# A change to a kernel

A Trainium2 kernel in raw Bass. Each change is traced through the code before it is run; then its result is given, and at the end why.

## The inputs

From the reference program:

~~~python
D_MODEL = 1024
BATCH = 1
SEQ = 1024
DEPTH = 2
N_MIXERS = 3
EPS = 1e-6
NEG_BIG = -1e30
POOL_WINDOWS = (2, 4, 8, 16)
POOL_WIDTH = 2 * D_MODEL
POOL_GROUP = POOL_WIDTH // len(POOL_WINDOWS)
ATT_GROUPS = ((128, 1), (512, 4), (2048, 16))
ATT_HEAD_DIM = 128
ATT_HEADS = D_MODEL // ATT_HEAD_DIM
ATT_WIDTH = ATT_HEADS * ATT_HEAD_DIM
ROPE_DIM = ATT_HEAD_DIM // 4
ROPE_THETA = 500000.0
RET_HEADS = 4
RET_QK_DIM = D_MODEL // RET_HEADS
RET_V_DIM = 2 * D_MODEL // RET_HEADS
RET_QK = RET_HEADS * RET_QK_DIM
RET_V = RET_HEADS * RET_V_DIM
RET_CHUNK = 128
RET_THETA = 10000.0
RET_DECAY_BASE = 5.0
N_POOL_LAYERS = len(range(0, DEPTH, N_MIXERS))
N_ATT_LAYERS = len(range(1, DEPTH, N_MIXERS))
N_RET_LAYERS = len(range(2, DEPTH, N_MIXERS))
kernel_name = "hybrid_pool_dilattn_retention_encoder"
F32 = jnp.float32
_drawn_inputs = setup_inputs
def setup_inputs(seed: int = 0) -> dict:
    key = jax.random.key(seed)
    ks = jax.random.split(key, 20)
    n_g = len(ATT_GROUPS)
    def dense(k, shape, fan_in):
        return jax.random.normal(k, shape, F32) * (fan_in ** -0.5)
    def gain(k, shape):
        return 1.0 + 0.02 * jax.random.normal(k, shape, F32)
    x = jax.random.normal(ks[0], (BATCH, SEQ, D_MODEL), F32)
    pool_norm = gain(ks[1], (N_POOL_LAYERS, D_MODEL))
    pool_w_in = dense(ks[2], (N_POOL_LAYERS, D_MODEL, 2 * POOL_WIDTH), D_MODEL)
    pool_w_group = dense(ks[3], (N_POOL_LAYERS, len(POOL_WINDOWS), POOL_GROUP, POOL_GROUP), POOL_GROUP)
    pool_scale = gain(ks[4], (N_POOL_LAYERS, POOL_WIDTH))
    pool_w_out = dense(ks[5], (N_POOL_LAYERS, POOL_WIDTH, D_MODEL), POOL_WIDTH)
    att_norm = gain(ks[6], (N_ATT_LAYERS, D_MODEL))
    att_w_in = dense(ks[7], (N_ATT_LAYERS, D_MODEL, 3 * n_g * ATT_WIDTH + ATT_WIDTH), D_MODEL)
    att_q_norm = gain(ks[8], (N_ATT_LAYERS, n_g, ATT_HEAD_DIM))
    att_k_norm = gain(ks[9], (N_ATT_LAYERS, n_g, ATT_HEAD_DIM))
    att_w_out = dense(ks[10], (N_ATT_LAYERS, ATT_WIDTH, D_MODEL), ATT_WIDTH)
    ret_norm = gain(ks[11], (N_RET_LAYERS, D_MODEL))
    ret_w_in = dense(ks[12], (N_RET_LAYERS, D_MODEL, 4 * RET_QK + 2 * RET_V), D_MODEL)
    ret_decay = (RET_DECAY_BASE + jnp.arange(RET_HEADS, dtype=F32))[None, None, :] \
        + 0.1 * jax.random.normal(ks[13], (N_RET_LAYERS, 2, RET_HEADS), F32)
    ret_w_out = dense(ks[14], (N_RET_LAYERS, RET_V, D_MODEL), RET_V)
    return {"x": x,
            "pool_norm": pool_norm, "pool_w_in": pool_w_in, "pool_w_group": pool_w_group,
            "pool_scale": pool_scale, "pool_w_out": pool_w_out,
            "att_norm": att_norm, "att_w_in": att_w_in, "att_q_norm": att_q_norm,
            "att_k_norm": att_k_norm, "att_w_out": att_w_out,
            "ret_norm": ret_norm, "ret_w_in": ret_w_in, "ret_decay": ret_decay, "ret_w_out": ret_w_out}
def setup_inputs(seed=0):
    import zlib
    import numpy as np
    out = dict(_drawn_inputs(seed))
    spreads = {}
    factors = {'pool_norm': 3.948,
     'pool_scale': 6.204,
     'att_norm': 8.0,
     'att_q_norm': 8.0,
     'att_k_norm': 8.0}
    for name, (base, spread) in spreads.items():
        noise = np.random.default_rng([zlib.crc32(name.encode()), seed]).standard_normal(out[name].shape)
        drawn = base * np.exp(spread * noise) if base else spread * noise
        out[name] = __import__('jax').numpy.asarray(drawn.astype(out[name].dtype))
    for name, factor in factors.items():
        out[name] = (out[name] * factor).astype(out[name].dtype)
    return out
~~~

## The kernel

This version passes the check below. Parts that the changes do not touch are left out, as marked.

~~~python
from contextlib import ExitStack
import concourse.bass as bass
from concourse import mybir
F32 = mybir.dt.float32
F32R = mybir.dt.float32r
I32 = mybir.dt.int32
ALU = mybir.AluOpType
ACT = mybir.ActivationFunctionType
AX_X = mybir.AxisListType.X
P = 128
EPS = 1e-6
ROPE = 32
SIDE = 64
STRIDE = (1, 4, 8)
RES = STRIDE[-1]
WINDOWS = (2, 4, 8, 16)
PAD = 8
def encoder_program(nc, x, pool_norm, pool_w_in, pool_w_group, pool_scale, pool_w_out, att_norm, att_w_in,
                    att_q_norm, att_k_norm, att_w_out, ident_d, mask0_d, mask1_d, mask2_d, cos_d, sin_d,
                    edge_d, out):
    T, D = x.shape[1], x.shape[2]
    TB, KD = T // P, D // P
    PW = pool_w_out.shape[1]
    NG = len(WINDOWS)
    GB = PW // NG // P
# ... lines 26 to 30 left out
    TPAD = T + SIDE
    KW = T + 2 * SIDE
    NCHUNK = (H // HALF) * NA
    Q, K, V, G, Z = range(5)
    CHUNKS = ((0, 0), (1, 0), (0, 1), (0, 2), (1, 1), (1, 2))
# ... lines 36 to 44 left out
    x1_d = nc.dram_tensor("x1_spill", (T, D), F32, kind="Internal").ap()
    x2_d = nc.dram_tensor("x2_spill", (TB, P, D), F32, kind="Internal").ap()
    u0_d = nc.dram_tensor("u0_spill", (H // HALF, T, HALF * HD), F32, kind="Internal").ap()
    u1_d = nc.dram_tensor("u1_spill", (H // HALF, TB, P, HALF * HD), F32, kind="Internal").ap()
# ... lines 49 to 54 left out
    unit_of = {}
# ... lines 56 to 65 stand in the diff
    for key in PLAIN:
        win_unit(*key)
    NPLAIN = len(units)
    for kind, g, h in COUPLES:
        win_unit(kind, g, 2 * h)
        win_unit(kind, g, 2 * h + 1)
    LATER = len(units)
# ... lines 73 to 85 left out
    for c, part in PARTS:
        half, g = CHUNKS[c]
        for i in range(4):
            if part == Z:
                add(("A", c, part, i), cols(w_out1, 0, D, half * HALF + i, 1), 1, D)
            else:
# ... lines 92 to 104 stand in the diff
        return NPLAIN + NPROD * n + i
    ctx = ExitStack()
    with ctx:
        def sb(name, shape, dt, stack=ctx):
            return stack.enter_context(nc.sbuf_tensor(name, shape, dt))
        sems = {}
        def sem(name):
            if name not in sems:
                sems[name] = ctx.enter_context(nc.semaphore(name))
            return sems[name]
        lead = sb("lead", [P, 24], F32)
# ... lines 116 to 122 stand in the diff
        with ExitStack() as spare:
            spare.enter_context(nc.sbuf_tensor("row0", [P, TPAD], F32))
            diff1 = sb("diff1", [P, 2, GB, T], F32R, spare)
            spare.enter_context(nc.sbuf_tensor("row1", [P, 1600], F32))
# ... lines 127 to 130 left out
        raw = sb("raw", [P, RAW, 1024], F32)
# ... lines 132 to 134 left out
        edge = sb("edge", [P, NG, 2, 8], F32)
        pscale = sb("pscale", [P, PW // P], F32)
# ... lines 137 to 139 left out
        with ExitStack() as l0:
            with ExitStack() as spare:
                whole = sb("whole", [P, KD, T], F32, spare)
            with ExitStack() as spare:
                tone = sb("tone", [P, KD, T], F32R, spare)
# ... lines 145 to 151 stand in the diff
            l0.enter_context(nc.sbuf_tensor("gap2", [P, 64], F32))
            with ExitStack() as spare:
                ttwo = sb("ttwo", [P, KD, T], F32R, spare)
            xs = sb("xs", [P, TB, D], F32, l0)
            bufU = sb("bufU", [P, T + 2 * PAD], F32, l0)
# ... lines 157 to 163 stand in the diff
            ub = sb("ub", [P, 4, HALF * HD], F32, l1)
# ... lines 165 to 198 left out
        pair = [ctx.enter_context(nc.psum_tensor(f"pair{i}", [P, 1024], F32)) for i in range(4)]
        def bank(i):
            return pair[i // 2][:, 512 * (i % 2):512 * (i % 2) + 512]
# ... lines 202 to 214 stand in the diff
        w_hi, w_lo, w_lo_pool, w_used = sem("w_hi"), sem("w_lo"), sem("w_lo_pool"), sem("w_used")
        const_in, ident_in, zero_set = sem("const_in"), sem("ident_in"), sem("zero_set")
# ... lines 217 to 219 left out
        sq_done, xn_done = sem("sq_done"), sem("xn_done")
        xt_half, hhi_half, hlo_half = sem("xt_half"), sem("hhi_half"), sem("hlo_half")
        xt_done, hhi_done, hlo_done, hpad_done = sem("xt_done"), sem("hhi_done"), sem("hlo_done"), sem("hpad_done")
        u_done, g_done, m_done, o_done = sem("u_done"), sem("g_done"), sem("m_done"), sem("o_done")
        u_copied, d_ready, dhi_done, diff_done = sem("u_copied"), sem("d_ready"), sem("dhi_done"), sem("diff_done")
        whole_set, t_sum, t_hi, t_lo = sem("whole_set"), sem("t_sum"), sem("t_hi"), sem("t_lo")
        s_sum, prod_done, kept, c_added, c21_done = (sem("s_sum"), sem("prod_done"), sem("kept"), sem("c_added"),
                                                     sem("c21_done"))
        d_out, g_out = [sem(f"d_out{i}") for i in range(2)], [sem(f"g_out{i}") for i in range(2)]
        d0_in, stage_in = sem("d0_in"), [sem(f"stage_in{i}") for i in range(8)]
        silu_done, z_ready, zhi_done, z_done, o_added = (sem("silu_done"), sem("z_ready"), sem("zhi_done"),
                                                         sem("z_done"), sem("o_added"))
# ... lines 232 to 248 left out
        dve_step, table_loaded = sem("dve_step"), sem("table_loaded")
        jobs = [("M", 0, 0)]
        for g in range(NG):
            jobs += [("M", g, 1), ("M", g, 2)] + [("O", g, 0, tb) for tb in range(TB)] + [("M", g, 3)]
            if g < NG - 1:
                jobs.append(("M", g + 1, 0))
            jobs += [("O", g, 1, tb) for tb in range(TB)]
        pair_of = {j: (n + 2) % 4 for n, j in enumerate(jobs)}
        for n, j in enumerate(jobs[-TB:]):
            pair_of[j] = n % 3
        users = [None] * 4
        before = {}
        for j in jobs:
# ... lines 262 to 376 left out
        def x_pair(layer, tb):
            return pair[2 if (layer, tb) == (0, 1) else 3]
# ... lines 379 to 390 left out
        def later_units(g, part):
            if part == 0:
                return (4,) if g == 0 else (6 * g + 2, 6 * g + 3, 6 * g + 4)
            return (6 * g + 5, 6 * g + 6, 6 * g + 7) if g < NG - 1 else (6 * g + 5,)
# ... lines 395 to 409 stand in the diff
            steps = (1, 2) if t < TB else (3, 5)
            return next_part(t) + steps.index(t % TB) if t < NT - TB and t % TB in steps else None
        def late_split(t):
            return t == LEAD if t < TB else t < NT - TB and t % TB == TB - 1
        rowsh, rowsl = hTh[:, 1:KD + 1, :], hTl[:, 1:KD + 1, :]
# ... lines 415 to 417 left out
        def _(sp):
# ... lines 419 to 441 left out
            def load_outputs(m):
                half, b = m // TB, m % TB
                if b == 0:
                    for i in range(4):
                        sp.wait_ge(u_out[i], 16 * (SPILLED[half] // 4))
                if m >= 2:
                    sp.wait_ge(merged, m - 1)
# ... lines 449 to 454 stand in the diff
            def load_diff0():
                sp.wait_ge(d_ready, GB * NG)
# ... lines 457 to 505 left out
            for u, (src, k, n) in enumerate(units):
                if u == 1:
                    sp.wait_ge(xin[1], 16)
                if u >= RAW:
# ... lines 510 to 523 stand in the diff
                    load_tables()
# ... lines 525 to 546 left out
        def _(pool):
# ... lines 548 to 551 left out
            def split_lo(u):
                pool.wait_ge(w_hi, item(u) + 1)
                nc.gpsimd.tensor_tensor(lo_view(u), raw[:, u % RAW, :], hi_view(u).bitcast(F32),
                                        ALU.subtract).then_inc(w_lo_pool, 1)
            def inverse_roots(layer, *tbs):
                for tb in tbs:
                    n = layer * TB + tb
                    c = slice(tb, tb + 1)
                    pool.wait_ge(sq_done, n + 1)
                    if layer:
                        pool.wait_ge(xn_done, TB)
                    nc.gpsimd.tensor_scalar(var[:, c], ss[:, c], 1.0 / D, EPS, ALU.mult, ALU.add).then_inc(var_done, 1)
                    pool.wait_ge(var_done, n + 1)
# ... lines 565 to 601 stand in the diff
                    nc.gpsimd.tensor_copy(mask1[:, e, :].rearrange("p (k i) -> p k i", k=2),
# ... lines 603 to 616 left out
        def _(pe):
# ... lines 618 to 620 left out
                return nc.tensor.matmul(out, ll, rh, start=False, stop=last, skip_group_check=onto)
            def transpose_x(layer, tb):
                n = layer * TB + tb
# ... lines 624 to 629 stand in the diff
                for kd in range(KD):
                    last = nc.tensor.transpose(x_pair(layer, tb)[:, kd * P:kd * P + P], buf[:, kd * P:kd * P + P],
# ... lines 632 to 635 left out
            def features_by_tokens(u, pr, kdn, rh, rl, col=0):
                wh, wl = wview(u, False), wview(u, True)
                for kd in range(kdn):
                    for hf in range(2):
                        last = three(pair[pr][:, 512 * hf:512 * hf + 512], wh[:, kd, col:col + P],
                                     wl[:, kd, col:col + P], rh(kd, hf), rl(kd, hf), kd == 0, kd == kdn - 1)
                return last
            def tok(t):
                return lambda kd, hf: t[:, kd, 512 * hf:512 * hf + 512]
# ... lines 645 to 647 left out
            for q in range(4):
                quarter = slice(256 * q, 256 * q + 256)
                for c in range(3):
                    if c == 0 and q == 0:
                        pe.wait_ge(hlo_done, 1)
                        pe.wait_ge(hlo_half, 1)
                    elif c == 0:
# ... lines 655 to 660 stand in the diff
                            pe.wait_ge(hlo_done, 2)
                        last = three(pair[c][:, quarter], wh[:, kd, :], wl[:, kd, :], rowsh[:, kd, quarter],
                                     rowsl[:, kd, quarter], kd == 0, kd == KD - 1)
                    if q == 3:
                        last.then_inc(u_done, 1)
# ... lines 666 to 685 stand in the diff
                          (X, lambda kd: (ttwo[:, HB + kd, left], ttwo[:, HB + kd, right]))]
                for i, (out, rhs) in enumerate(moving):
                    if i == 0:
# ... lines 689 to 705 stand in the diff
                        pe.wait_ge(kept, 3 * n + 2)
# ... lines 707 to 904 left out
        def _(dve):
            steps = [0]
            def link(ins):
                steps[0] += 1
                ins.then_inc(dve_step, 1)
                dve.wait_ge(dve_step, steps[0])
            def split_lo(u):
                dve.wait_ge(w_hi, item(u) + 1)
                nc.vector.tensor_tensor(lo_view(u), raw[:, u % RAW, :], hi_view(u).bitcast(F32),
                                        ALU.subtract).then_inc(w_lo, 1)
            def split_product(n, i):
                dve.wait_ge(w_hi, product(n, i) + 1)
                nc.vector.tensor_tensor(product_view(n, i, True), source(n, i), product_view(n, i, False).bitcast(F32),
                                        ALU.subtract).then_inc(w_lo, 1)
# ... lines 919 to 926 left out
            def norm_x(layer):
                def lows(tb):
                    n = layer * TB + tb
                    if n == 1:
                        for part, (high, low) in enumerate(((hhi_half, hlo_half), (hhi_done, hlo_done))):
                            kds = slice(KD // 2 * part, KD // 2 * (part + 1))
                            dve.wait_ge(high, 1 if part == 0 else 2)
                            nc.vector.tensor_tensor(rowsl[:, kds, P:2 * P],
                                                    x_pair(0, 1)[:, 512 * part:512 * part + 512].rearrange(
                                                        "p (k c) -> p k c", c=P),
                                                    rowsh[:, kds, P:2 * P].bitcast(F32), ALU.subtract).then_inc(low, 1)
                        return
                    dve.wait_ge(hhi_done, n + 1)
                    nc.vector.tensor_tensor(rowsl[:, :, P * tb:P * tb + P],
                                            x_pair(layer, tb)[:, :].rearrange("p (k c) -> p k c", k=KD),
                                            rowsh[:, :, P * tb:P * tb + P].bitcast(F32), ALU.subtract).then_inc(hlo_done, 1)
                def scale(tb):
                    dve.wait_ge(rstd_done, layer * TB + tb + 1)
                    if tb >= 2:
                        dve.wait_ge(xt_done, layer * TB + tb - 1)
# ... lines 947 to 951 left out
                if layer == 0:
# ... lines 953 to 958 left out
                    split_lo(1)
                    for tb in range(2, TB, 2):
# ... lines 961 to 967 stand in the diff
                add(1)
                add(2)
# ... lines 970 to 990 left out
                lows(7)
# ... lines 992 to 998 stand in the diff
                b11, b12, b21, b22 = (whole[:, upper, left], whole[:, upper, right], whole[:, lower, left],
                                      whole[:, lower, right])
                dve.wait_ge(whole_set, TB)
                nc.vector.tensor_tensor(b22, b22, b12, ALU.subtract).then_inc(t_sum, 1)
                nc.vector.tensor_tensor(b12, b12, b11, ALU.subtract).then_inc(t_sum, 1)
                dve.wait_ge(t_sum, 2)
                nc.vector.tensor_tensor(b11, b22, b11, ALU.add).then_inc(t_sum, 1)
                dve.wait_ge(t_sum, 3)
                nc.vector.tensor_tensor(b21, b21, b11, ALU.subtract).then_inc(t_sum, 1)
# ... lines 1008 to 1029 stand in the diff
                                               in1=u[:, PAD:PAD + T], op0=ALU.mult, op1=ALU.subtract).then_inc(d_ready, 1)
            def plain_window(c):
                dve.wait_ge(u_copied, c + 1)
                window(0, c)
            def add_quarter(n, i):
                X, Y, W = couple_banks(n)
                src, h, p, q, right = ((W, 0, 2, 0, 0), (X, 2, 5, 1, 1), (Y, 1, 6, 0, 1))[i]
                kind, g, hh = COUPLES[n]
                dve.wait_ge(prod_done, NPROD * n + p)
                dve.wait_ge(kept, 3 * n + h + 1)
                if i < 2:
# ... lines 1041 to 1053 stand in the diff
                d = diffs[g % 2]
                dve.wait_ge(dhi_done, n + 1)
# ... lines 1056 to 1064 left out
            def z_low(n):
                dve.wait_ge(zhi_done, n + 1)
                nc.vector.tensor_tensor(zl[:, n % 2, :], staged(("S", n))[0], zh[:, n % 2, :].bitcast(F32),
                                        ALU.subtract).then_inc(z_done, 1)
# ... lines 1069 to 1119 stand in the diff
            z_first(0)
# ... lines 1121 to 1298 left out
        def _(act):
            for tb in range(2):
                act.dma_start(xs[:, tb, :], x2[P * tb:P * tb + P, :]).then_inc(xin[tb], 16)
            def split_hi(u):
                act.wait_ge(raw_in[u % RAW], 16 * (u // RAW + 1))
                if UNITS0 <= u < UNITS0 + R1:
                    act.wait_ge(m_done, GB * NG)
                elif u >= UNITS0:
                    act.wait_ge(*unit_released(u - R1))
# ... lines 1308 to 1316 stand in the diff
                    act.wait_ge(raw_in[u % RAW], 16 * (u // RAW + 1))
# ... lines 1318 to 1329 stand in the diff
                    n = layer * TB + tb
                    if n == 1:
                        for part, (turned, high) in enumerate(((xt_half, hhi_half), (xt_done, hhi_done))):
                            kds = slice(KD // 2 * part, KD // 2 * (part + 1))
                            act.wait_ge(turned, 1 if part == 0 else 2)
                            nc.scalar.activation(rowsh[:, kds, P:2 * P],
                                                 x_pair(0, 1)[:, 512 * part:512 * part + 512].rearrange(
                                                     "p (k c) -> p k c", c=P), ACT.Copy).then_inc(high, 1)
                        return
                    act.wait_ge(xt_done, n + 1)
# ... lines 1340 to 1345 stand in the diff
                        act.wait_ge(xin[tb], 16)
# ... lines 1347 to 1359 left out
                if layer == 0:
                    split_hi(0)
# ... lines 1362 to 1373 stand in the diff
                    split_hi(UNITS0 + i)
# ... lines 1375 to 1383 left out
                nc.scalar.activation(rowsh[:, :, T:TPAD], rowsh[:, :, 0:SIDE].bitcast(F32),
                                     ACT.Copy).then_inc(hpad_done, 1)
            act.wait_ge(zero_set, 1)
# ... lines 1387 to 1396 stand in the diff
                    act.wait_ge(d_out[c % 2], 16)
                nc.scalar.activation(ubuf[:, c % 2, PAD:PAD + T], pair[pair_of[("U", 0, c)]][:, :],
# ... lines 1399 to 1423 stand in the diff
                act.wait_ge(c_added, 3 * n + i + 1)
                part = gbuf[q][:, 512 * right:512 * right + 512]
                nc.scalar.activation(part, part, ACT.Silu).then_inc(silu_done, 1)
            def last_quarter(n):
                X, Y, W = couple_banks(n)
# ... lines 1429 to 1436 left out
            def gates(n):
                kind, g, hh = COUPLES[n]
# ... lines 1439 to 1445 stand in the diff
                if g == 0:
                    act.wait_ge(d0_in, 16 * GB)
                    act.wait_ge(prod_done, NPROD * (NCOUPLE - 1) + 4)
                    src = diff0_stage(c)
# ... lines 1450 to 1455 left out
            def z_high(n):
                act.wait_ge(z_ready, n + 1)
                if n >= 2:
# ... lines 1459 to 1512 stand in the diff
                n = GB * g
# ... lines 1514 to 1694 left out
    half = ROPE // 2
# ... lines 1696 to 1699 left out
    edge = np.ones((len(WINDOWS), 2, 8), f32)
# ... lines 1701 to 1725 left out
~~~

## The check

Each version is built for the chip and then run in the instruction-level simulator with its race detector on. The run must end, and the outputs must be finite and agree with the reference within bounds. A version can fail by a data race, a semaphore race, a deadlock, NaN or inf, wrong values, a read of memory that it has not written, or a refusal by the build. The simulator fills memory that was never written with NaN and refuses most reads of bytes that still belong to an earlier tile.

## Change 1, to the kernel above

~~~diff
--- before.py
+++ after.py
@@ -56,10 +56,10 @@
     def add(key, src, k, n):
         unit_of[key] = len(units)
         units.append((src, k, n))
-    PLAIN = [("U", 0, 0), ("U", 0, 1), ("U", 0, 2), ("U", 0, 3), ("G", 0, 0), ("G", 0, 1)]
+    PLAIN = [("U", 0, c) for c in range(GB)]
     u_couples = [("U", g, h) for g in range(1, NG) for h in range(GB // 2)]
-    g_couples = [("G", 0, 1)] + [("G", g, h) for g in range(1, NG) for h in range(GB // 2)]
-    COUPLES = [k for both in zip(u_couples, g_couples) for k in both] + g_couples[len(u_couples):]
+    g_couples = [("G", g, h) for g in range(NG) for h in range(GB // 2)]
+    COUPLES = [k for both in zip(g_couples, u_couples) for k in both] + g_couples[len(u_couples):]
     NCOUPLE, NPROD = len(COUPLES), 7
     def win_unit(kind, g, c):
         add((kind, g, c), cols(w_in0, (g * GB + c) * P + (PW if kind == "G" else 0), P, 0, KD), KD, P)
@@ -92,13 +92,13 @@
                 base = (3 * NA if part == G else 3 * g + part) * D + half * HALF * HD
                 add(("A", c, part, i), cols(w_in1, base, HALF * HD, 2 * i, 2), 2, HALF * HD)
     NU = len(units)
-    R0, R1, RAW, GRANULES = 4, 6, 2, 10
+    R0, R1, RAW, GRANULES = 4, 6, 2, 8
     def slot(u):
         if u >= UNITS0:
             return (u - UNITS0) % R1
-        return u % (GRANULES // 2) if u < NPLAIN else (u - LATER + 2) % R0
+        return u % R0 if u < NPLAIN else (u - LATER + 1) % R0
     def granule(n, i):
-        return (2 * (NPLAIN % (GRANULES // 2)) + NPROD * n + i) % GRANULES
+        return (NPROD * n + i) % GRANULES
     def item(u):
         return u if u < NPLAIN else u - LATER + NPLAIN + NPROD * NCOUPLE
     def product(n, i):
@@ -116,7 +116,7 @@
         with ExitStack() as spare:
             bufG = sb("bufG", [P, T], F32, spare)
         with ExitStack() as spare:
-            side = sb("side", [P, KD + 1, TPAD], F32, spare)
+            spare.enter_context(nc.sbuf_tensor("rows_h", [P, KD + 1, TPAD], F32))
             squares = sb("squares", [P, D], F32, spare)
         with ExitStack() as spare:
             side2 = sb("side2", [P, 2, KD + 1, TPAD], F32, spare)[:, 1, :, :]
@@ -145,7 +145,7 @@
             diff0 = sb("diff0", [P, 2, GB, T], F32R, l0)
             w0 = sb("w0", [P, R0, 2, 1024], F32R, l0)
             with ExitStack() as spare:
-                w0x = sb("w0x", [P, 1, 2, 1024], F32R, spare)
+                sums = sb("sums", [P, 4, 512], F32, spare)
                 ubuf = sb("ubuf", [P, 2, T + 2 * PAD], F32, spare)
             zh = sb("zh", [P, 2, T], F32R, l0)
             zl = sb("zl", [P, 2, T], F32R, l0)
@@ -157,7 +157,6 @@
             bufS = sb("bufS", [P, T + 2 * PAD], F32, l0)
             diffs = (diff0, diff1)
             gbuf = (bufG, squares)
-            sums = [side[:, 1 + i, T // 2:T] for i in range(4)]
             held = [side2[:, 1 + i, T // 2:T] for i in range(3)]
         with ExitStack() as l1:
             w1 = sb("w1", [P, R1, 2, 1024], F32R, l1)
@@ -202,13 +201,13 @@
         def ring(u):
             if u >= UNITS0:
                 return w1[:, slot(u), :, :]
-            return w0[:, slot(u), :, :] if slot(u) < R0 else w0x[:, 0, :, :]
+            return w0[:, slot(u), :, :]
         def wview(u, lo):
             src, k, n = units[u]
             return ring(u)[:, 1 if lo else 0, :].rearrange("p (k c) -> p k c", k=k)
         def product_view(n, i, lo):
             at = granule(n, i)
-            both = (w0[:, at // 2, :, :] if at // 2 < R0 else w0x[:, 0, :, :])[:, at % 2, :]
+            both = w0[:, at // 2, at % 2, :]
             return both[:, 512:1024] if lo else both[:, 0:512]
         xin = [sem(f"xin{i}") for i in range(TB)]
         raw_in = [sem(f"raw_in{i}") for i in range(RAW)]
@@ -395,15 +394,16 @@
         def turned(i):
             upper, lower = slice(0, KD // 2), slice(KD // 2, KD)
             left, right = slice(0, T // 2), slice(T // 2, T)
-            rows, half, buf, place = ((lower, left, ttwo, lower), (lower, right, ttwo, upper),
-                                      (upper, left, tone, lower), (upper, right, tone, upper))[i]
-            return whole[:, rows, half], buf[:, place, left], buf[:, place, right]
+            src = whole[:, (lower, lower, upper, upper)[i], (right, left, left, right)[i]]
+            buf, rows = ((ttwo, upper), (ttwo, lower), (tone, lower), (tone, upper))[i]
+            first, second = buf[:, rows, left], buf[:, rows, right]
+            return (src, second, first) if i == 2 else (src, first, second)
         def diff0_stage(c):
             return (bufU[:, 0:T], bufS[:, 0:T], ubuf[:, 0, 0:T], ubuf[:, 1, 0:T])[c]
         def source(n, i):
             if i < 2:
                 return raw[:, 0, 512 * i:512 * i + 512]
-            return sums[(1, 0, 2, 3)[i - 2]] if i < 6 else raw[:, 1, 512:1024]
+            return sums[:, (1, 0, 2, 3)[i - 2], :] if i < 6 else raw[:, 1, 512:1024]
         def next_part(t):
             return (t // TB + 1) * 4 + UNITS0
         def early_split(t):
@@ -449,6 +449,11 @@
                 sp.dma_start(ub[:, 2 * (m % 2), :],
                              u0_d[half].rearrange("(j r) c -> r j c", r=RES)[b]).then_inc(uin[m % 2], 16)
                 sp.dma_start(ub[:, 2 * (m % 2) + 1, :], u1_d[half, b]).then_inc(uin[m % 2], 16)
+            def load_constants():
+                sp.dma_start(pscale[:, :], pool_scale[0].rearrange("(c p) -> p c", p=P),
+                             allow_slow_non_contiguous=True).then_inc(const_in, 16)
+                sp.dma_start(edge[:, :, :, :].rearrange("p g a b -> p (g a b)"),
+                             edge_d.to_broadcast([P, NG * 16])).then_inc(const_in, 16)
             def store_diff(g, c):
                 sp.wait_ge(d_ready, GB * g + c + 1)
                 sp.dma_start(d_d[GB * g + c], ubuf[:, c % 2, PAD:PAD + T]).then_inc(d_out[c % 2], 16)
@@ -510,14 +515,16 @@
                     sp.wait_ge(*raw_released(u - RAW))
                 sp.dma_start(raw[:, u % RAW, :].rearrange("p (k c) -> p k c", k=k), src).then_inc(raw_in[u % RAW], 16)
                 key = key_of[u]
-                if u == NPLAIN + 1:
+                if u == 3:
+                    load_constants()
+                if u == NPLAIN + 3:
                     for c in range(GB):
                         store_diff(0, c)
-                elif NPLAIN + 1 < u < LATER and u % 2:
-                    n = (u - NPLAIN) // 2 - 1
-                    if n >= 1 and COUPLES[n - 1][0] == "U":
-                        store_diff(COUPLES[n - 1][1], 2 * COUPLES[n - 1][2])
-                        store_diff(COUPLES[n - 1][1], 2 * COUPLES[n - 1][2] + 1)
+                elif NPLAIN + 3 < u < LATER and u % 2:
+                    kind, g, h = COUPLES[(u - NPLAIN) // 2 - 2]
+                    if kind == "U":
+                        store_diff(g, 2 * h)
+                        store_diff(g, 2 * h + 1)
                 elif LATER <= u < UNITS0:
                     load_later(u - LATER)
                 if key == ("A", 0, K, 3):
@@ -565,37 +572,26 @@
                     nc.gpsimd.tensor_tensor(rstd[:, c], var[:, c], neg_half[:, 0:1], ALU.pow).then_inc(rstd_done, 1)
             def norm_x(layer):
                 if layer == 0:
-                    inverse_roots(layer, *range(5))
-                    for tb in range(TB):
-                        put_together(tb)
-                        if tb < 3:
-                            inverse_roots(layer, 5 + tb)
+                    inverse_roots(layer, *range(TB))
                     return
                 inverse_roots(layer, 0, 1, 2)
                 for i in range(4):
                     split_lo(UNITS0 + i)
                     inverse_roots(layer, 3 + i)
                 inverse_roots(layer, 7)
-            def put_together(tb):
-                pool.wait_ge(hlo_done, tb + 1)
-                tokens_ = slice(P * tb, P * tb + P)
-                nc.gpsimd.tensor_tensor(whole[:, :, tokens_], rowsh[:, :, tokens_].bitcast(F32),
-                                        rowsl[:, :, tokens_].bitcast(F32), ALU.add).then_inc(whole_set, 1)
             def weight_sums(n):
                 for i in range(2):
                     u = NPLAIN + 2 * n + i
                     pool.wait_ge(raw_in[u % RAW], 16 * (u // RAW + 1))
                 if n:
                     pool.wait_ge(w_lo, product(n - 1, 5) + 1)
-                else:
-                    pool.wait_ge(g_done, 2)
                 a11, a12, a21, a22 = (raw[:, 0, 0:512], raw[:, 0, 512:1024], raw[:, 1, 0:512], raw[:, 1, 512:1024])
-                nc.gpsimd.tensor_tensor(sums[0], a21, a22, ALU.add).then_inc(s_sum, 1)
+                nc.gpsimd.tensor_tensor(sums[:, 0, :], a21, a22, ALU.add).then_inc(s_sum, 1)
                 pool.wait_ge(s_sum, 4 * n + 1)
-                nc.gpsimd.tensor_tensor(sums[1], sums[0], a11, ALU.subtract).then_inc(s_sum, 1)
-                nc.gpsimd.tensor_tensor(sums[2], a11, a21, ALU.subtract).then_inc(s_sum, 1)
+                nc.gpsimd.tensor_tensor(sums[:, 1, :], sums[:, 0, :], a11, ALU.subtract).then_inc(s_sum, 1)
+                nc.gpsimd.tensor_tensor(sums[:, 2, :], a11, a21, ALU.subtract).then_inc(s_sum, 1)
                 pool.wait_ge(s_sum, 4 * n + 2)
-                nc.gpsimd.tensor_tensor(sums[3], a12, sums[1], ALU.subtract).then_inc(s_sum, 1)
+                nc.gpsimd.tensor_tensor(sums[:, 3, :], a12, sums[:, 1, :], ALU.subtract).then_inc(s_sum, 1)
             def order_masks():
                 pool.wait_ge(mask_in, 16 * 2)
                 for e in range(2):
@@ -624,6 +620,8 @@
                 pe.wait_ge(xn_done, n + 1)
                 if tb and n > 1:
                     pe.wait_ge(hlo_done, n)
+                    if layer == 0:
+                        pe.wait_ge(whole_set, n)
                 elif layer:
                     pe.wait_ge(*released(before["x"]))
                 buf = (bufU, bufS)[tb % 2]
@@ -655,6 +653,8 @@
                         pe.wait_ge(hlo_done, 2 * q + 2)
                     if q == 0:
                         pe.wait_ge(*lo_ready(c))
+                        if c == 2:
+                            pe.wait_ge(whole_set, 2)
                     wh, wl = wview(unit_of[("U", 0, c)], False), wview(unit_of[("U", 0, c)], True)
                     for kd in range(KD):
                         if c == 0 and q == 0 and kd == KD // 2:
@@ -666,20 +666,17 @@
                     elif c < 2:
                         transpose_x(0, 2 * q + 2 + c)
             for job in PLAIN[3:]:
-                kind, g, c = job
-                if kind == "G":
-                    pe.wait_ge(u_copied, c + 1)
+                pe.wait_ge(whole_set, TB)
                 u = unit_of[job]
                 pe.wait_ge(*lo_ready(u))
-                features_by_tokens(u, pair_of[job], KD, tok(rowsh), tok(rowsl)).then_inc(
-                    u_done if kind == "U" else g_done, 1)
+                features_by_tokens(u, pair_of[job], KD, tok(rowsh), tok(rowsl)).then_inc(u_done, 1)
             HB = KD // 2
             left, right = slice(0, T // 2), slice(T // 2, T)
             def couple(n):
                 X, Y, W = couple_banks(n)
                 moving = [(X, lambda kd: (rowsh[:, kd, left], rowsl[:, kd, left])),
                           (W, lambda kd: (rowsh[:, HB + kd, left], rowsl[:, HB + kd, left])),
-                          (X, lambda kd: (tone[:, HB + kd, left], tone[:, HB + kd, right])),
+                          (X, lambda kd: (tone[:, HB + kd, right], tone[:, HB + kd, left])),
                           (Y, lambda kd: (tone[:, kd, left], tone[:, kd, right])),
                           (X, lambda kd: (ttwo[:, kd, left], ttwo[:, kd, right])),
                           (Y, lambda kd: (rowsh[:, HB + kd, right], rowsl[:, HB + kd, right])),
@@ -689,17 +686,19 @@
                         if n >= 2:
                             pe.wait_ge(c21_done, n - 1)
                         else:
-                            pe.wait_ge(*((silu_done, 1) if n == 0 else (u_copied, 3)))
+                            pe.wait_ge(u_copied, 1 if n == 0 else 3)
                     elif i == 1:
                         if n >= 2:
                             pe.wait_ge(c_added, 3 * (n - 2) + 1)
                         else:
-                            pe.wait_ge(*((silu_done, 2) if n == 0 else (u_copied, 4)))
+                            pe.wait_ge(u_copied, 2 if n == 0 else 4)
                     elif i == 2:
                         pe.wait_ge(kept, 3 * n + 1)
                         if n == 0:
+                            pe.wait_ge(t_lo, 3)
+                    elif i == 3:
+                        if n == 0:
                             pe.wait_ge(t_lo, 4)
-                    elif i == 3:
                         if n >= 2:
                             pe.wait_ge(c_added, 3 * (n - 2) + 3)
                     elif i == 4:
@@ -961,7 +960,8 @@
                         scale(tb)
                         scale(tb + 1)
                         lows(tb)
-                        split_lo(tb // 2 + 1)
+                        if tb < 6:
+                            split_lo(tb // 2 + 1)
                         lows(tb + 1)
                     return
                 add(0)
@@ -992,7 +992,6 @@
                 dve.wait_ge(hlo_done, TB + 1)
                 nc.vector.tensor_copy(rowsl[:, :, T:TPAD], rowsl[:, :, 0:SIDE].bitcast(F32)).then_inc(hpad_done, 1)
             norm_x(0)
-            dve.wait_ge(const_in, 16 * 2)
             def turned_sums():
                 upper, lower = slice(0, KD // 2), slice(KD // 2, KD)
                 left, right = slice(0, T // 2), slice(T // 2, T)
@@ -1008,22 +1007,27 @@
             def turned_low(i):
                 src, high, low = turned(i)
                 dve.wait_ge(t_hi, i + 1)
+                if i == 2:
+                    dve.wait_ge(t_lo, 2)
                 nc.vector.tensor_tensor(low, src, high.bitcast(F32), ALU.subtract).then_inc(t_lo, 1)
-            def window(g, c):
+            def window(g, c, part=None):
                 w, q = WINDOWS[g], c % 2
+                if part != 1 and GB * g + c:
+                    dve.wait_ge(d_ready, GB * g + c)
                 u = ubuf[:, q, :]
-                if GB * g + c:
-                    dve.wait_ge(d_ready, GB * g + c)
-                src, spare_, k = u, [bufU, bufS], 1
+                src, spare_, k, n = u, [bufU, bufS], 1, 0
                 while k < w:
                     ext = w // 2 - k
                     lo, num = PAD - ext, T + 2 * ext
                     s = max(k // 2, 1)
                     a, b = (-1, 0) if k == 1 else (-s, s)
                     dst = spare_[0]
-                    link(nc.vector.tensor_tensor(dst[:, lo:lo + num], src[:, lo + a:lo + a + num],
-                                                 src[:, lo + b:lo + b + num], ALU.add))
-                    src, spare_, k = dst, spare_[::-1], 2 * k
+                    if part is None or part == n // 2:
+                        link(nc.vector.tensor_tensor(dst[:, lo:lo + num], src[:, lo + a:lo + a + num],
+                                                     src[:, lo + b:lo + b + num], ALU.add))
+                    src, spare_, k, n = dst, spare_[::-1], 2 * k, n + 1
+                if part == 0:
+                    return
                 ends = src[:, PAD:PAD + T].rearrange("p (a b) -> p a b", b=8)[:, 0:TB * 16:TB * 16 - 1, :]
                 link(nc.vector.tensor_tensor(ends, ends, edge[:, g, :, :], ALU.mult))
                 nc.vector.scalar_tensor_tensor(out=u[:, PAD:PAD + T], in0=src[:, PAD:PAD + T], scalar=1.0 / w,
@@ -1041,13 +1045,16 @@
                     dve.wait_ge((d_out if kind == "U" else g_out)[q], 16 * (GB // 2 * g + hh))
                 dst = ubuf[:, q, PAD:PAD + T] if kind == "U" else gbuf[q][:, :]
                 nc.vector.tensor_tensor(dst[:, 512 * right:512 * right + 512], src, held[h], ALU.add).then_inc(c_added, 1)
-            def couple_windows(n):
+            def first_window(n):
                 kind, g, hh = COUPLES[n]
                 if kind == "U":
                     dve.wait_ge(c_added, 3 * n + 3)
                     window(g, 2 * hh)
+            def second_window(n, part):
+                kind, g, hh = COUPLES[n]
+                if kind == "U":
                     dve.wait_ge(c21_done, n + 1)
-                    window(g, 2 * hh + 1)
+                    window(g, 2 * hh + 1, part)
             def diff_low(g, c):
                 n = GB * g + c
                 src = diff0_stage(c) if g == 0 else staged(("D", g, c))[0]
@@ -1069,51 +1076,47 @@
             nc.vector.memset(ubuf[:, :, 0:PAD], 0.0)
             link(nc.vector.memset(ubuf[:, :, PAD + T:], 0.0))
             turned_sums()
-            split_lo(5)
-            for i in range(4):
-                turned_low(i)
+            turned_low(0)
+            turned_low(1)
+            split_product(0, 0)
+            split_product(0, 1)
+            turned_low(2)
+            for i in range(2, NPROD):
+                split_product(0, i)
+            turned_low(3)
             dve.wait_ge(xt_done, TB)
+            dve.wait_ge(const_in, 16 * 2)
             plain_window(0)
             plain_window(1)
-            split_product(0, 0)
-            split_product(0, 1)
-            plain_window(2)
-            plain_window(3)
-            for i in range(2, NPROD):
-                split_product(0, i)
             add_quarter(0, 0)
+            add_quarter(0, 1)
             split_product(1, 0)
             split_product(1, 1)
-            add_quarter(0, 1)
-            split_product(1, 2)
             add_quarter(0, 2)
-            for i in range(3, NPROD):
+            plain_window(2)
+            for i in range(2, NPROD):
                 split_product(1, i)
-            couple_windows(0)
-            for i in range(3):
-                split_product(2, i)
+            plain_window(3)
             for n in range(1, NCOUPLE):
+                add_quarter(n, 0)
                 if n < NCOUPLE - 1:
-                    split_product(n + 1, 3)
-                    add_quarter(n, 0)
-                    for i in range(4, NPROD):
+                    for i in range(5):
                         split_product(n + 1, i)
+                    second_window(n - 1, 0)
                     add_quarter(n, 1)
+                    second_window(n - 1, 1)
+                    split_product(n + 1, 5)
                     add_quarter(n, 2)
-                    couple_windows(n)
-                    if n < NCOUPLE - 2:
-                        for i in range(3):
-                            split_product(n + 2, i)
-                    else:
-                        split_lo(LATER)
+                    split_product(n + 1, 6)
+                    first_window(n)
                 else:
-                    add_quarter(n, 0)
-                    split_lo(LATER + 1)
+                    split_lo(LATER)
                     diff_low(0, 0)
                     diff_low(0, 1)
                     add_quarter(n, 1)
                     diff_low(0, 2)
                     diff_low(0, 3)
+                    split_lo(LATER + 1)
                     add_quarter(n, 2)
                     split_lo(LATER + 2)
                     split_lo(LATER + 3)
@@ -1308,9 +1311,7 @@
                 elif u >= LATER + R0:
                     act.wait_ge(*unit_released(u - R0))
                 elif u >= LATER:
-                    act.wait_ge(prod_done, (84, 86, 90, 91)[u - LATER])
-                elif u == GRANULES // 2:
-                    act.wait_ge(u_done, 1)
+                    act.wait_ge(prod_done, NPROD * (NCOUPLE - 1) + (1, 3, 5, 7)[u - LATER])
                 nc.scalar.activation(hi_view(u), raw[:, u % RAW, :], ACT.Copy).then_inc(w_hi, 1)
             def split_product(n, i):
                 for u in ((NPLAIN + 2 * n,) if i < 2 else (NPLAIN + 2 * n + 1,) if i == 6 else ()):
@@ -1318,12 +1319,10 @@
                 if 2 <= i < 6:
                     act.wait_ge(s_sum, 4 * n + (2, 1, 3, 4)[i - 2])
                 p = NPROD * n + i
-                if p >= GRANULES - 2:
-                    act.wait_ge(*((prod_done, p - GRANULES + 1) if p >= GRANULES else (g_done, 2)))
-                elif p < 6:
-                    act.wait_ge(u_done, p // 2 + 2)
+                if p < GRANULES:
+                    act.wait_ge(u_done, p // 2 + 1)
                 else:
-                    act.wait_ge(g_done, 1)
+                    act.wait_ge(prod_done, p - GRANULES + 1)
                 nc.scalar.activation(product_view(n, i, False), source(n, i), ACT.Copy).then_inc(w_hi, 1)
             def norm_x(layer):
                 def highs(tb):
@@ -1340,6 +1339,11 @@
                     nc.scalar.activation(rowsh[:, :, P * tb:P * tb + P],
                                          x_pair(layer, tb)[:, :].rearrange("p (k c) -> p k c", k=KD),
                                          ACT.Copy).then_inc(hhi_done, 1)
+                def keep_whole(tb):
+                    act.wait_ge(xt_done, tb + 1)
+                    nc.scalar.activation(whole[:, :, P * tb:P * tb + P],
+                                         x_pair(0, tb)[:, :].rearrange("p (k c) -> p k c", k=KD),
+                                         ACT.Copy).then_inc(whole_set, 1)
                 def square(tb):
                     n = layer * TB + tb
                     if layer == 0:
@@ -1362,12 +1366,17 @@
                     highs(0)
                     highs(1)
                     split_hi(1)
+                    keep_whole(0)
+                    keep_whole(1)
                     for tb in range(2, TB, 2):
                         square(tb)
                         square(tb + 1)
                         highs(tb)
-                        split_hi(tb // 2 + 1)
+                        keep_whole(tb)
+                        if tb < 6:
+                            split_hi(tb // 2 + 1)
                         highs(tb + 1)
+                        keep_whole(tb + 1)
                     return
                 square(2)
                 for i in range(3):
@@ -1387,10 +1396,6 @@
             nc.scalar.activation(squares[:, 0:1], zero[:, :], ACT.Square).then_inc(table_loaded, 1)
             act.wait_ge(table_loaded, 1)
             norm_x(0)
-            act.dma_start(pscale[:, :], pool_scale[0].rearrange("(c p) -> p c", p=P),
-                          allow_slow_non_contiguous=True).then_inc(const_in, 16)
-            act.dma_start(edge[:, :, :, :].rearrange("p g a b -> p (g a b)"),
-                          edge_d.to_broadcast([P, NG * 16])).then_inc(const_in, 16)
             def copy_u(c):
                 act.wait_ge(u_done, c + 1)
                 if c >= 2:
@@ -1399,25 +1404,17 @@
                                      ACT.Copy).then_inc(u_copied, 1)
             def store_gate(n):
                 act.dma_start(g_d[n], gbuf[n % 2][:, :]).then_inc(g_out[n % 2], 16)
-            def plain_gate(c):
-                act.wait_ge(g_done, c + 1)
-                act.wait_ge(xn_done, TB)
-                nc.scalar.activation(gbuf[c][:, :], pair[pair_of[("G", 0, c)]][:, :], ACT.Silu).then_inc(silu_done, 1)
-                act.wait_ge(silu_done, c + 1)
-                store_gate(c)
             def turned_high(i):
                 src, high, low = turned(i)
-                act.wait_ge(t_sum, 4)
+                act.wait_ge(t_sum, (1, 4, 3, 2)[i])
                 if i >= 2:
-                    act.wait_ge(t_lo, (2, 3)[i - 2])
+                    act.wait_ge(t_lo, (1, 3)[i - 2])
                 nc.scalar.activation(high, src, ACT.Copy).then_inc(t_hi, 1)
             def keep(n, i):
                 X, Y, W = couple_banks(n)
                 act.wait_ge(prod_done, NPROD * n + (1, 3, 4)[i])
                 if n:
                     act.wait_ge(c_added, 3 * (n - 1) + (1, 3, 2)[i])
-                else:
-                    act.wait_ge(g_done, 2)
                 nc.scalar.activation(held[i], (X, X, Y)[i], ACT.Copy).then_inc(kept, 1)
             def gate_quarter(n, i):
                 q, right = ((0, 0), (1, 1), (0, 1))[i]
@@ -1439,7 +1436,7 @@
                 if kind == "G":
                     for i in range(3):
                         gate_quarter(n, i)
-                    act.wait_ge(silu_done, 2 + 3 * (g_couples.index(COUPLES[n]) + 1))
+                    act.wait_ge(silu_done, 3 * (g_couples.index(COUPLES[n]) + 1))
                     store_gate(GB * g + 2 * hh)
             def diff_high(g, c):
                 d = diffs[g % 2]
@@ -1459,54 +1456,49 @@
                     act.wait_ge(o_done, 2 * TB * ((n - 2) // GB) + TB * ((n - 2) % GB // 2) + TB)
                 nc.scalar.activation(zh[:, n % 2, :], staged(("S", n))[0], ACT.Copy).then_inc(zhi_done, 1)
             copy_u(0)
-            split_hi(5)
             copy_u(1)
-            for i in range(4):
-                turned_high(i)
-            plain_gate(0)
+            turned_high(0)
             split_product(0, 0)
             split_product(0, 1)
+            turned_high(1)
+            turned_high(2)
+            for i in range(2, NPROD):
+                split_product(0, i)
+            turned_high(3)
+            for i in range(3):
+                keep(0, i)
+            split_product(1, 0)
+            split_product(1, 1)
             copy_u(2)
+            for i in range(2, 5):
+                split_product(1, i)
             copy_u(3)
-            plain_gate(1)
-            split_product(0, 2)
-            keep(0, 0)
-            for i in range(3, NPROD):
-                split_product(0, i)
-            keep(0, 1)
-            keep(0, 2)
-            for i in range(NPROD):
+            for i in range(5, NPROD):
                 split_product(1, i)
+            gates(0)
             last_quarter(0)
-            for i in range(3):
-                split_product(2, i)
             for n in range(1, NCOUPLE):
                 more = n < NCOUPLE - 1
                 keep(n, 0)
                 if more:
-                    split_product(n + 1, 3)
-                    split_product(n + 1, 4)
+                    split_product(n + 1, 0)
+                    split_product(n + 1, 1)
                 else:
-                    split_hi(LATER + 1)
+                    split_hi(LATER)
                 keep(n, 1)
-                if more:
-                    split_product(n + 1, 5)
                 keep(n, 2)
                 if more:
-                    split_product(n + 1, 6)
+                    for i in range(2, NPROD):
+                        split_product(n + 1, i)
                 else:
                     for c in range(GB):
                         diff_high(0, c)
+                    split_hi(LATER + 1)
                 gates(n)
                 if not more:
                     split_hi(LATER + 2)
                 last_quarter(n)
-                if n < NCOUPLE - 2:
-                    for i in range(3):
-                        split_product(n + 2, i)
-                elif more:
-                    split_hi(LATER)
-                else:
+                if not more:
                     split_hi(LATER + 3)
             z_high(0)
             for g in range(NG):
~~~

### Trace

1. Hunks in order.
- PLAIN becomes four U units. COUPLES becomes G-first: 8 G and 6 U, so NCOUPLE = 14.
- GRANULES is 8, with new `slot` and `granule`; `w0x` is gone.
- `side` becomes a placeholder, and `sums` gets its own `[P, 4, 512]`.
- `turned` is reordered, with halves swapped for i == 2.
- The constants' DMAs move from ACT to SP at u == 3, and the `store_diff` points move.
- Pool loses `put_together` and a `g_done` wait. ACT gains `keep_whole`, which reads PSUM `x_pair` and writes `whole`.
- PE gains `whole_set` waits and new `u_copied` and `t_lo` waits.
- DVE's window is split in parts, and the DVE and ACT schedules are rewritten.

2. Space and aliasing. `sums` is 4·512·4 = 8192 B where `w0x` was 8192 B, so `ubuf` keeps its address. `zh` (8192 B) later lies on `sums`. The last readers of `sums` are product (13,5) on ACT and DVE. `z_high(0)` follows on ACT and waits `z_ready`, after DVE's work. The `side` placeholder has 9·1088·4 = 39168 B, as before, so `squares` and `held` do not move. Closed.

3. Ring. Plain units 0..3 take slots 0..3. Product p uses granule p % 8.
- For p < 8, ACT waits `u_done, p // 2 + 1`: p = 0 waits 1, p = 6 and 7 wait 4, the plain unit in slot p // 2.
- p = 8 waits prod_done 1, and p = 97 waits 90. Each is the previous user of that granule.
- The last eight products, 90..97, sit in granules 2..7, 0, 1. LATER takes slot 1 (products 90, 91) and waits 91 + 1 = 92. LATER+1 takes slot 2 and waits 94, +2 takes slot 3 and waits 96, +3 takes slot 0 and waits 98.

All match.

4. Counting order of `w_hi` and `w_lo`. ACT issues units 0..3, products (0,0..6), (1,0..6), then (n+1,0..6) for n = 1..12, then LATER..LATER+3. DVE's printed products and LATER units follow the same order. `item` gives LATER as 4 + 98 = 102, which agrees.

5. Does `turned` destroy data before it is read? `whole` and `tone` share addresses. After the sums, lower-right holds B22-B12, upper-right B12-B11, upper-left their combination and lower-left the last difference.
- i = 0 copies lower-right to `ttwo` upper after t_sum 1.
- i = 1 copies lower-left to `ttwo` lower after t_sum 4.
- i = 2 writes its high part over lower-right after t_lo 1 and its low part over lower-left after t_lo 2.
- i = 3 writes its high part over upper-left after t_lo 3; its low part goes in place.

The swapped halves for i == 2 are matched by `tone[:, HB + kd, right], tone[:, HB + kd, left]`. Product 2 waits t_lo 3 and product 3 waits t_lo 4. Closed.

6. Do the removed `g_done` waits expose `held`? `held` lies on `rowsl` upper-right, which plain matmuls read. `keep(0,0)` waits prod_done 1, and that matmul follows U3 on PE. The Trainium skill's TensorE page says matmuls complete in program order. Pool no longer reads `rowsl` here. `sums` no longer lies on `rowsh`, so its removed wait is not needed.

7. `whole_set`. `transpose_x(0, tb)` for tb ≥ 2 waits `whole_set, n`: tile 2 waits 2 and tile 7 waits 7, so pair 3's earlier copy is finished. Tile 1's copy is in pair 2; c == 2 waits `whole_set, 2`. U3 waits 8. ACT's copy of tile tb precedes everything it does for later tiles, so no cycle arises.

8. Does `keep_whole(tb)` meet DVE? ACT runs `highs(tb)`, increments `hhi_done`, then reads the same pair again. DVE's `lows(tb)` waits only `hhi_done` and reads that pair too. Nothing orders the two. Both are reads, so no bytes can change and no data race in the ordinary sense exists. The Trainium skill's PSUM page, however, reports that ScalarE and VectorE reads of one bank and quadrant collide on silicon. Whether the simulator's detector counts read against read does not follow from the code. This stays the main risk.

9. Startup. SP issues u = 7 and then `store_diff(0, 0..3)`. `copy_u(2)` needs d_out[0] = 16; `plain_window(0)` comes before any need of `copy_u(2)`. DVE then runs `add_quarter(0,0)` (prod 2, kept 1), `add_quarter(0,1)` (prod 5, kept 3) and product (1,0), (1,1), whose ACT halves precede `copy_u(2)`. `plain_window(2)` waits u_copied 3. `copy_u(3)` needs d_out[1], from window 1. No cycle.

10. Middle, n = 2 (G) after U(1,0) at n = 1. DVE does products (3,0..4), then `second_window(1, 0)`, waiting c21_done 2, which ACT reached at the end of its n = 1. Part 0 runs ladder steps 0 and 1, part 1 the rest; the buffers alternate even for skipped steps, and `add_quarter(2, 1)` writes `gbuf`. SP's u = 11 stores COUPLES[1] after loading couple 3's second unit. U(1,1) waits d_out 48, which that store supplies.

11. End. U at n = 11 finishes in DVE's n = 12; SP stores it at u = 31 < LATER = 32. At n = 13 ACT does `split_hi(LATER)`, the keeps, the four diffs, LATER+1 and `gates`, and DVE's order meets it. `silu_done` drops the 2 of the plain gates: 3 per G couple.

12. The last couple changes parity (12 to 13), so it holds the other pairs when job ("M", 0, 0) on pair 2 starts. The bank waits for that job are in left-out lines; not guessed.

13. Constants. `pscale` and `edge` are loaded earlier into their own storage, and DVE waits `const_in, 32` before the first window. Closed.

14. Weighing. Counts, aliases and schedules close. The riskiest new access is `keep_whole` beside `lows`: its reads and the later PE overwrites are ordered by PE's `whole_set` waits, leaving only read against read. The expectation is a pass, with a bank conflict as the chief alternative.

Verdict before the run: it passes the check (chance of passing: 62 in 100).

### Result

The version failed with a data race.

~~~text
PsumBankConflict: PSUM bank conflict (core 0): Activation READ(pair3) and the earlier DVE READ(pair3) both use PSUM bank 6, partitions 0-31, and nothing orders them: the earlier instruction is DVE instruction #4 and engine Activation is only synchronized with DVE instructions through #2.
Prior Instruction I-11475 : DVE TensorTensor wait:S[hhi_done]>=1 out=[dt.float32r@hTl_set+1088:[[9792, 128], [1088, 8], [1, 128]]] in=[dt.float32@pair3_set:[[1024, 128], [1, 1024]], dt.float32@hTh_set+1088:[[9792, 128], [1088, 8], [1, 128]]] op=AluOpType.subtract  update:S[hlo_done]++1
Current Instruction I-15104 : ACT Activation wait:S[xt_done]>=1 out=[dt.float32@whole_set:[[8192, 128], [1024, 8], [1, 128]]] in=[dt.float32@pair3_set:[[1024, 128], [1, 1024]], 0, 1, 0] func=ActivationFunctionType.Copy  update:S[whole_set]++1
~~~

## Trying a fix

Step 8 names this pair: ACT I-15104 is `keep_whole`, DVE I-11475 is `lows`, both reading `pair3` bank 6. The `xt_done` wait orders no DVE read; the detector does count read against read. ACT must wait `hlo_done`, which `lows` raises to `tb + 1` for tile tb.

~~~diff
--- before.py
+++ after.py
@@ -1341,5 +1341,5 @@
                                          ACT.Copy).then_inc(hhi_done, 1)
                 def keep_whole(tb):
-                    act.wait_ge(xt_done, tb + 1)
+                    act.wait_ge(hlo_done, tb + 1)
                     nc.scalar.activation(whole[:, :, P * tb:P * tb + P],
                                          x_pair(0, tb)[:, :].rearrange("p (k c) -> p k c", k=KD),
~~~

Tile 1 raises `hlo_done` only after its second half, so `tb + 1` holds for every tile. `lows(tb)` needs the squares and `highs(tb)`, all issued on ACT before `keep_whole(tb)`, and no later ACT work, so no cycle appears. `lows(tb + 1)` still follows the copy through `hhi_done`. The larger risk is a fault that the early stop hid in the rewritten couple schedules, or in the bank handover to `("M", 0, 0)`, part of which rests on left-out lines. Chance of passing: 66 in 100.

The patched version failed with a data race.

~~~text
PsumBankConflict: PSUM bank conflict (core 0): PE WRITE(pair2) and the earlier DVE READ(pair2) both use PSUM bank 5, partitions 0-31, and nothing orders them: the earlier instruction is DVE instruction #249 and engine PE is only synchronized with DVE instructions through #247. Two engines may not access one 2048-byte PSUM bank within the same 32-partition quadrant at the same time, reads included and whether or not their bytes overlap (here partitions 0-127 on DVE and 0-127 on PE): the bank is one single-ported RAM per partition and the hardware does not arbitrate. On trn2 the NEFF runs to completion and NRT reports TRAINIUM_NC_ERROR_TYPE_PSUM_COLLISION (NRT_EXEC_COMPLETED_WITH_ERR, code 1004), a colliding read can return corrupted data and a colliding Activation or DVE write is mostly dropped; measured for every pairing of a PE write, an Activation read or write and a DVE read or write in one block, clean across quadrants and across banks. Order the two with a semaphore wait, or put them on different banks. (neuron-cc's scheduler fences such pairs, in a pass concourse does not run; 
~~~

### A second try, on top of the first

The `pair3` conflict no longer shows; this is a second fault that it hid, the one step 12 left open. If each left-out body issues one instruction, DVE reaches #240 at the end of n = 12, #247 is `diff_low(0, 3)`, and #249 is `add_quarter(13, 2)`, reading Y. The write to `pair2` is then likely `("M", 0, 0)`, which reads all four differences and so follows #247. The change made NCOUPLE 14 by rewriting `COUPLES`, so the last couple likely holds pairs 2 and 3, where couple 12 held 0 and 1. Both Y's `add_quarter` and X's `last_quarter` must precede that job. Its waits are left out, but the printed schedules can put both reads ahead of the fourth difference, for which the job must wait.

~~~diff
--- before.py
+++ after.py
@@ -1116,7 +1116,7 @@
                     add_quarter(n, 1)
                     diff_low(0, 2)
+                    add_quarter(n, 2)
                     diff_low(0, 3)
                     split_lo(LATER + 1)
-                    add_quarter(n, 2)
                     split_lo(LATER + 2)
                     split_lo(LATER + 3)
@@ -1492,13 +1492,12 @@
                         split_product(n + 1, i)
                 else:
-                    for c in range(GB):
+                    for c in range(GB - 1):
                         diff_high(0, c)
-                    split_hi(LATER + 1)
                 gates(n)
-                if not more:
-                    split_hi(LATER + 2)
                 last_quarter(n)
                 if not more:
-                    split_hi(LATER + 3)
+                    diff_high(0, GB - 1)
+                    for i in range(1, 4):
+                        split_hi(LATER + i)
             z_high(0)
             for g in range(NG):
~~~

`last_quarter(13)` precedes `diff_high(0, 3)` on ACT and `add_quarter(13, 2)` precedes `diff_low(0, 3)` on DVE, so a wait for the fourth difference covers both reads. `gates(13)` needs `c_added` 42, which DVE reaches after `diff_low(0, 2)`, whose high part ACT has already issued; no cycle appears. The LATER units keep their order in `w_hi` and `w_lo`. What remains is a wait inside the left-out bodies, or a later fault still hidden. Chance of passing: 74 in 100.

The patched version passed the check.

The run confirms both patches together; the first failed alone, the second was not run alone, and the patched version was not run on a chip. They cure both conflicts. ACT's copy now gives up its overlap with DVE's read of the tile, and the fourth difference waits behind `gates(13)` too. That the PE write is `("M", 0, 0)`, what that job waits for and which banks the last couple holds were inferred, since those lines are left out; that the job is on pair 2 follows from the printed `pair_of`. "`lows(tb + 1)` still follows the copy" is false for tb = 0: `highs(1)` precedes `keep_whole(0)`, harmlessly, on `pair[2]`.

## Why change 1 failed

The deciding rule is on the Trainium skill's PSUM page: different engines on one bank and quadrant at the same time collide, "reads against reads included". Before the change Pool's `put_together` built `whole` from SBUF rows after `hlo_done`, so ACT's second read of the pair, after `highs`, did not exist.

The second fault falls under the same rule, for a bank that passes to its next user: the next user must be ordered after the last read of every bank and quadrant that it writes, whichever other engine makes it. By the count in the second try, the PE write followed DVE only through the last difference, and Y of the last couple was read after it. On ACT `last_quarter(13)`, taken to read X, also came after the four differences; the message shows only the DVE read. Before the change NCOUPLE was 13, so the last couple was likely on the other two pairs. With 14 the parity moved, and the next writer of pair 2 had to wait for both reads; the patch gets this by putting them ahead of the fourth difference.

A chip would be exposed too: overlapping ScalarE and VectorE reads raised `PSUM_COLLISION` and mostly returned wrong data. Whether the accesses overlap in time in this kernel was not measured.

The trace in hindsight. Step 8 found the first pair but did not count it as a fault. It assumed that two reads cannot make a race and left the detector's rule open. The PSUM page that it cites measured ScalarE-read with VectorE-read raising the error on 20 of 20 executes. With no wait between the two reads, that was enough to forecast the conflict. Its remark that "no bytes can change" also misses the harm: on the chip the readers themselves get wrong data.

Step 14 repeated the slip by treating "only read against read" as a remaining risk and not as a fault. Step 7's counts hold, but its waits order PE's later writes against the copies, not ACT against DVE. Its reason that ACT's copy of a tile precedes everything ACT does for later tiles is false: `highs(1)` runs before `keep_whole(0)`. That order makes no cycle, because `transpose_x(0, 1)` has no `whole_set` wait.

Step 12 pointed at the second fault: it saw the parity change and named pair 2 and `("M", 0, 0)`, and rightly left the unseen waits open. Step 14 then wrote that the schedules close and did not carry this open point into its weighing.

To carry over. When a change adds an access to a PSUM bank that another engine also uses, look for waits that order the two: on one bank and quadrant, even read against read is a conflict, whether or not the bytes overlap. When it changes the parity of a rotation over banks, recheck which reads the next user of each bank must wait for.
